# A change to a kernel

A Trainium2 kernel in raw Bass. Each change is traced through the code before it is run; then its result is given, and at the end why.

## The inputs

From the reference program:

~~~python
D_MODEL = 1024
BATCH = 1
SEQ = 512
DEPTH = 1
D_MIX = D_MODEL
ATTN_WIDTH = D_MIX // 2
SSM_WIDTH = D_MIX - ATTN_WIDTH
QK_NOPE_DIM = 128
QK_ROPE_DIM = 64
V_HEAD_DIM = 128
N_ATTN_HEADS = ATTN_WIDTH // V_HEAD_DIM
Q_RANK = D_MODEL // 4
KV_RANK = D_MODEL // 8
ROPE_THETA = 10000.0
Q_BLOCK = 128
SSM_GROUP_CH = 16
SSM_GROUPS = SSM_WIDTH // SSM_GROUP_CH
SSM_STATE = 64
DT_MIN = 1e-3
DT_MAX = 1e-1
EPS = 1e-6
SPLITS = (Q_RANK, KV_RANK, QK_ROPE_DIM, ATTN_WIDTH, SSM_WIDTH, SSM_WIDTH)
D_IN = sum(SPLITS)
DEPTH_2 = 2
HEAD_DIM = 64
N_NSA_HEADS = 8
N_NSA_KV = 2
NSA_GROUP = N_NSA_HEADS // N_NSA_KV
N_FOX_HEADS = 8
MIX_WIDTH = (N_NSA_HEADS + N_FOX_HEADS) * HEAD_DIM
N_BRANCH = 3
CMP_LEN = 32
CMP_STRIDE = 16
CMP_HIDDEN = 256
SEL_BLOCK = 64
SEL_TOPK = 16
WINDOW = 512
SEL_Q_BLOCK = 32
ROPE_THETA_2 = 500000.0
ROPE_DIMS = HEAD_DIM // 4
D_FF = 4 * D_MODEL
NORM_EPS = 1e-6
NEG_INF = -1e30
FORCED_SCORE = 1e4
NSA_Q_COLS = N_NSA_HEADS * HEAD_DIM
def setup_inputs(seed=0):
    out = dict(first_inputs(seed))
    for name, value in second_inputs(seed + 1).items():
        if name != "x":
            out[name + "_2"] = value
    return out
def setup_inputs(seed=0):
    import zlib
    import numpy as np
    out = dict(_drawn_inputs(seed))
    spreads = {}
    factors = {'s5_lam_re': 200.0,
     'b_glu': 8.0,
     'b_nsa_gate_2': 36.326,
     'cmp_pos_k_2': 8.0,
     'cmp_b1_k_2': 64.0,
     'cmp_b2_k_2': 200.0,
     'cmp_b1_v_2': 8.0,
     'cmp_b2_v_2': 6.528,
     's5_lam_im': 24.896,
     's5_log_dt': 26.168,
     's5_b_re': 34.376,
     's5_b_im': 34.432,
     's5_c_re': 34.008,
     's5_c_im': 34.472}
    for name, (base, spread) in spreads.items():
        noise = np.random.default_rng([zlib.crc32(name.encode()), seed]).standard_normal(out[name].shape)
        drawn = base * np.exp(spread * noise) if base else spread * noise
        out[name] = __import__('jax').numpy.asarray(drawn.astype(out[name].dtype))
    for name, factor in factors.items():
        out[name] = (out[name] * factor).astype(out[name].dtype)
    return out
~~~

## The kernel

This version passes the check below. Parts that the changes do not touch are left out, as marked.

~~~python
from contextlib import ExitStack
from collections import namedtuple
import numpy as np
import concourse.bass as bass
from concourse import mybir
F32 = mybir.dt.float32
F32R = mybir.dt.float32r
I32 = mybir.dt.int32
ALU = mybir.AluOpType
ACT = mybir.ActivationFunctionType
AX_X = mybir.AxisListType.X
P = 128
SEQ = 512
D = 1024
T = SEQ // P
KD = D // P
EPS = 1e-6
Q_RANK, KV_RANK, ROPE1 = 256, 128, 64
H1, NOPE, VD = 4, 128, 128
WIDE = 512
G, CH, ST = 32, 16, 64
L = 8
NC = SEQ // L
NQ, GQ = 4, 8
SCALE1 = float(NOPE + ROPE1) ** -0.5
DEPTH = 2
HD = 64
NH, KVG = 8, 2
CMP_LEN, CMP_STRIDE, CMP_HID = 32, 16, 256
NCMP = (SEQ - CMP_LEN) // CMP_STRIDE + 1
LP = CMP_LEN // 2
DFF = 4 * D
NF = DFF // P
SCALE2 = float(HD) ** -0.5
C_Q, C_KC, C_VC, C_KS, C_VS, C_KW, C_VW, C_GATE, C_FQ, C_FK, C_FV, C_FF = [
    int(v) for v in np.cumsum([0, 512, 128, 128, 128, 128, 128, 128, 24, 512, 512, 512])]
NGATE = 24
IN2 = C_FF + 8
BIG_NEG = 1e30
NS = 8
NPJ, NPM = 24, 6
FG, NG = 8, NF // 8
J_OUT, J_MLP = NPJ, NPJ + KD
NST = 6
# ... lines 45 to 51 stand in the diff
    if f < 4:
        return J_MLP + f
    if f >= 4 * NST + 4:
        return J_LATE + f - 4 * NST - 4
    d, r = divmod(f - 4, 4)
    return J_MLP + 4 + 12 * d + (0, 5, 8, 11)[r]
def step_number(n):
    return J_MLP + 4 + 12 * (n // 4) + (1, 3, 6, 9)[n % 4]
def relu_number(f):
    return 5 * (f // 2) + f % 2 + 1 if f < F_PLAIN else 5 * NPAIR + f - F_PLAIN + 1
A11, A12, A22, S1, S2, S3, S4 = range(7)
B11, B21, B22, T1, T3, T2, T4 = range(7)
PRODUCTS = ((A11, B11), (A12, B21), (A22, T4), (S4, B22), (S1, T1), (S2, T2), (S3, T3))
NU, NU2 = 96, 48
ROWS = 128
def rope_table_2():
    half = HD // 4 // 2
    inv = np.float32(500000.0) ** (-np.arange(half, dtype=np.float32) * np.float32(2.0) / np.float32(HD // 4))
    ang = np.arange(SEQ, dtype=np.float32)[None, :] * inv.astype(np.float32)[:, None]
    c = np.ones((HD, SEQ), np.float32)
    s = np.zeros((HD, SEQ), np.float32)
    c[:half], c[half:2 * half] = np.cos(ang), np.cos(ang)
    s[:half], s[half:2 * half] = -np.sin(ang), np.sin(ang)
    return np.concatenate([c, c]), np.concatenate([s, s])
def swap_matrix(block, half, sign=1.0):
    m = np.zeros((P, P), np.float32)
    for b in range(0, P, block):
        for r in range(half):
            m[b + half + r, b + r] = 1.0
            m[b + r, b + half + r] = sign
    return m
def constants():
    q = np.arange(P)
    tri = np.zeros((P, SEQ), np.float32)
    tri[:, SEQ - P:] = np.where(q[None, :] <= q[:, None], 0.0, BIG_NEG)
    tok = np.arange(SEQ).reshape(T, P).T
    end = np.full(32, 10 ** 6)
    end[:NCMP] = np.arange(NCMP) * CMP_STRIDE + CMP_LEN - 1
# ... lines 90 to 146 left out
def build(nc, a, out, first=True, second=True):
    names = (
# ... lines 149 to 156 left out
        "mixT_hi mixT_lo up_ps u_act u_pool prod t_sum z_sum down mlp_sum "
# ... lines 158 to 160 left out
    with ExitStack() as ctx:
        sem = namedtuple("Semaphores", names)(*[ctx.enter_context(nc.semaphore("s_" + n)) for n in names])
# ... lines 163 to 194 left out
        BIG = sb("BIG", BIGW)
# ... lines 196 to 213 left out
        U_ALL = [BIG[:, n:n + 1792] for n in (4096, 5888, 26368)]
        A21_ = carve(3584, 2, 256)
# ... lines 216 to 250 left out
        def step_done(l, n):
            return 7 * (NSTEP * l + n + 1)
# ... lines 253 to 262 left out
        if second:
            for l in range(DEPTH):
# ... lines 265 to 285 left out
                def up_unit(f):
                    colblock(f"up{f}_{l}", a["w_up_2"][l], P * f, P, sem.up_ps, NF * l + f + 1)
# ... lines 288 to 303 left out
                for f in range(4 * NST + 5, NF):
                    up_unit(f)
                for half in range(2):
                    for i in range(4):
                        f = F_PLAIN + 2 * i
# ... lines 309 to 361 left out
        def split_lo(eng, l, j):
            u, hi, lo, whole = parts_of(l, j)
            eng.wait_ge(sem.w_hi, NSPLIT * l + j + 1)
            nc.vector.tensor_tensor(lo, whole, hi.bitcast(F32), ALU.subtract).then_inc(sem.w_lo, 1)
# ... lines 366 to 370 left out
            u = by_name[f"up{f}_{l}"]
            hi = WH_MLP[f] if f < 4 else UP_HI[f % 2]
            return u, hi[:], WR_R[:, u.slot, :], WR[:, u.slot, :]
        def up_hi(act, l, f):
            u, hi, lo, whole = up_parts(l, f)
            act.wait_ge(wring[u.slot], u.landed)
            if f == 5:
                act.wait_ge(sem.post_y, 8 * (B1 + 2 * l + 1))
            elif f >= 6:
                act.wait_ge(sem.up_ps, NF * l + f - 1)
            nc.scalar.activation(hi, whole, ACT.Copy).then_inc(sem.w_hi, 1)
        def up_lo(dve, l, f):
            u, hi, lo, whole = up_parts(l, f)
            dve.wait_ge(sem.w_hi, NSPLIT * l + up_number(f) + 1)
            nc.vector.tensor_tensor(lo, whole, hi.bitcast(F32), ALU.subtract).then_inc(sem.w_lo, 1)
        def down_parts(l, i):
            u = by_name[f"dn{i}_{l}"]
            return u, WH_MLP[i % 4][:], WR_R[:, u.slot, :], WR[:, u.slot, :]
        def down_hi(act, l, i):
            u, hi, lo, whole = down_parts(l, i)
            act.wait_ge(wring[u.slot], u.landed)
            if i < 4:
                act.wait_ge(sem.prod, step_done(l, NSTEP - 1))
            else:
                act.wait_ge(sem.down, down_count(l, 0, i - 4))
            nc.scalar.activation(hi, whole, ACT.Copy).then_inc(sem.w_hi, 1)
        def down_lo(dve, l, i):
            u, hi, lo, whole = down_parts(l, i)
            dve.wait_ge(sem.w_hi, NSPLIT * l + J_DOWN + i + 1)
            nc.vector.tensor_tensor(lo, whole, hi.bitcast(F32), ALU.subtract).then_inc(sem.w_lo, 1)
        def set_free(queue, l, n):
            if n < 2:
                queue.wait_ge(sem.up_ps, NF * l + 2 * n + 2)
            else:
                queue.wait_ge(sem.prod, step_done(l, n - 2))
        def step_hi(act, l, n):
            u, i = by_name[f"st{n}_{l}"], n % 2
            act.wait_ge(wring[u.slot], u.landed)
# ... lines 409 to 415 stand in the diff
            dve.wait_ge(wring[u.slot], u.landed)
            set_free(dve, l, n)
            b = WR[:, u.slot, :].rearrange("p (b c) -> p b c", c=256)
            dve_link(nc.vector.tensor_tensor(t[:, 0:512].rearrange("p (b c) -> p b c", c=256), b[:, 1::2, :], b[:, 0:2, :], ALU.subtract))
            dve_link(nc.vector.tensor_tensor(t[:, 512:768], b[:, 3, :], t[:, 0:256], ALU.subtract))
# ... lines 421 to 427 stand in the diff
                .then_inc(sem.w_lo, 1)
        def step_lo_sums(dve, l, n):
            i = n % 2
            dve.wait_ge(sem.w_hi, NSPLIT * l + step_number(n) + 2)
            nc.vector.tensor_tensor(WH_MLP[2 * i][:], T_ALL[i], WH_MLP[2 * i + 1][:].bitcast(F32), ALU.subtract).then_inc(sem.w_lo, 1)
        def step_right(l, n, b):
            u, i = by_name[f"st{n}_{l}"], n % 2
            if b == B11:
                return H11[i][:], WR_R[:, u.slot, 0:256]
            if b in (B21, B22):
                c = 256 * (b - B21)
                return H2[i][:, c:c + 256], WR_R[:, u.slot, 512 + c:768 + c]
            c = 256 * (b - T1)
            return WH_MLP[2 * i + 1][:, c:c + 256], WH_MLP[2 * i][:, c:c + 256]
        def product(out_, w, x, start, stop):
            nc.tensor.matmul(out_, w[0], x[0], start=start, stop=False)
            nc.tensor.matmul(out_, w[0], x[1], start=False, stop=False)
            return nc.tensor.matmul(out_, w[1], x[0], start=False, stop=stop)
        def norm_square(act, v, t, ready):
            act.wait_ge(*ready)
            if v or t:
                act.wait_ge(sem.sq, T * v + t)
            if v and t == 0:
                act.wait_ge(sem.rstd, T * v)
            nc.scalar.activation(junk if v else BIG[:, 6144:6144 + D], X[:, t, :], ACT.Square, accum_out=ss[:, t:t + 1]).then_inc(sem.sq, 1)
        def norm_rstd(pool, v, t):
            pool.wait_ge(sem.sq, T * v + t + 1)
            if v:
                pool.wait_ge(sem.xn, T * (v - 1) + t + 1)
            pool_link(nc.gpsimd.tensor_scalar(ms[:, t:t + 1], ss[:, t:t + 1], 1.0 / D, EPS, ALU.mult, ALU.add))
            nc.gpsimd.tensor_tensor(rstd[:, t:t + 1], ms[:, t:t + 1], neghalf[:, 0:1], ALU.pow).then_inc(sem.rstd, 1)
        def norm_scale(dve, v, t):
            dve.wait_ge(sem.rstd, T * v + t + 1)
            if T * v + t >= 2:
                dve.wait_ge(sem.xT, 2 * (T * v + t - 1))
            nc.vector.tensor_scalar(xn[:, t % 2, :], X[:, t, :], rstd[:, t:t + 1], None, ALU.mult).then_inc(sem.xn, 1)
        def norm_bank(v, t, half):
# ... lines 465 to 506 left out
        def norm_lo(pool, v, low, t):
            for i in (2 * t, 2 * t + 1):
                hi, lo, whole = norm_parts(low, i)
                pool.wait_ge(sem.x_hi, 8 * (v - 1) + i + 1)
                nc.gpsimd.tensor_tensor(lo, whole, hi.bitcast(F32), ALU.subtract).then_inc(sem.hT, 1)
# ... lines 512 to 530 left out
        def post_factor(pool, w, t):
# ... lines 532 to 534 left out
            pool_link(nc.gpsimd.tensor_tensor(pms[:, t:t + 1], pss[:, t, 0:1], pss[:, t, 1:2], ALU.add))
            pool_link(nc.gpsimd.tensor_scalar(pms[:, t:t + 1], pms[:, t:t + 1], 1.0 / D, EPS, ALU.mult, ALU.add))
# ... lines 537 to 545 left out
        def post_add(dve, w, t):
            dve.wait_ge(sem.post_rstd, T * w + t + 1)
            dve.wait_ge(sem.post_y, 8 * w + order_of(w).index((t, 1)) + 1)
            nc.vector.scalar_tensor_tensor(X[:, t, :], Y[:, t, :], prstd[:, t:t + 1], X[:, t, :],
                                           ALU.mult, ALU.add).then_inc(sem.x_new, 1)
# ... lines 551 to 615 left out
        def dve_link(ins, eng=nc.vector):
            chains["dve"] += 1
            ins.then_inc(sem.dve_chain, 1)
            eng.wait_ge(sem.dve_chain, chains["dve"])
        def pool_link(ins, eng=nc.gpsimd):
            chains["pool"] += 1
            ins.then_inc(sem.pool_chain, 1)
            eng.wait_ge(sem.pool_chain, chains["pool"])
# ... lines 624 to 854 left out
        def s5_pe_taps(pe, q):
# ... lines 856 to 858 left out
            for b in range(2):
                for part in range(3):
                    for j in range(4):
# ... lines 862 to 864 left out
                        if part == 0:
                            last = nc.tensor.matmul(lo, BB[:, GQ + g, :], M3[:, GQ + g, CH:NK * CH], start=True, stop=True)
                        elif part == 1:
# ... lines 868 to 872 left out
        def s5_pe_outputs(pe, q):
# ... lines 874 to 877 left out
            for j in range(GQ // 2):
                for part in range(3):
                    for i in range(2):
                        g = 2 * j + i
                        y = ps[5][NC * i:NC * i + NC, P * j:P * j + P]
                        if part == 0:
                            last = nc.tensor.matmul(y, UT[:, GQ * q + g, :], TT[:, g, :], start=True, stop=True)
                        elif part == 1:
# ... lines 886 to 1014 left out
        def reduce_angle(x, t1, t2):
            dve_link(TS(t1, x, 1.0 / TWO_PI, ROUND, ALU.mult, ALU.add))
            dve_link(TS(t1, t1, ROUND, None, ALU.subtract))
            for part in (PI2_A, PI2_B, PI2_C):
                dve_link(nc.vector.scalar_tensor_tensor(x, t1, -part, x, ALU.mult, ALU.add))
# ... lines 1020 to 1022 left out
            return TS(t2, t2, -1.0, float(np.float32(np.pi / 2)), ALU.mult, ALU.add)
        def cmul(out_c, out_s, ac, as_, bc, bs, t1, t2):
# ... lines 1025 to 1028 left out
            TT2(out_c, out_c, t1, ALU.subtract)
            dve_link(TT2(out_s, out_s, t2, ALU.add))
        def one_params(dve):
# ... lines 1032 to 1045 left out
            dve_link(TS(T1, T1, 1.0, None, ALU.subtract))
# ... lines 1047 to 1050 left out
            dve_link(TT2(CRE, CRE, T2, ALU.add))
            dve_link(TT2(CIM, CIM, T1, ALU.subtract))
            dve_link(TT2(T1, LR, LR, ALU.mult))
            dve_link(TT2(DEN, LI, LI, ALU.mult))
            dve_link(TT2(DEN, DEN, T1, ALU.add))
# ... lines 1056 to 1074 left out
            for n in range(5):
# ... lines 1076 to 1078 left out
                dve_link(TS(WP[:, 0, n + 1, :], TMP[:, 0:DG], -2.0, 1.0, ALU.mult, ALU.add))
# ... lines 1080 to 1110 left out
        def s5_weights(dve, q):
# ... lines 1112 to 1122 left out
            TT2(four(BB), four(BB), t, ALU.add)
            dve_link(TT2(four(BW), four(BW), t2, ALU.subtract))
# ... lines 1125 to 1132 left out
        def s5_inputs(q, d):
# ... lines 1134 to 1141 left out
            return TT2(M1[:, b_, :].rearrange("p g n -> p (g n)"), M1[:, b_, :].rearrange("p g n -> p (g n)"),
                       TMP[:, 0:GQ * P], ALU.add)
# ... lines 1144 to 1151 left out
        def s5_powers(q, d):
# ... lines 1153 to 1161 left out
            return TT2(M3[:, b_, :].rearrange("p g n -> p (g n)"), M3[:, b_, :].rearrange("p g n -> p (g n)"),
                       TMP[:, 0:GQ * NK * CH], ALU.add)
        def s5_main(dve, q):
# ... lines 1165 to 1168 left out
            def turn_back(d):
# ... lines 1170 to 1173 left out
                TT2(states(d), states(d), turned(d), ALU.add).then_inc(sem.turned, 1)
                dve.wait_ge(sem.turned, 4 * q + d + 1)
            def scans(d):
                for g in range(GQ):
                    dg = G * d + GQ * q + g
                    last = nc.vector.tensor_tensor_scan(SA[:, GQ * d + g, :], DECAY[:, dg:dg + 1].to_broadcast([P, NC]),
                                                        SV[:, GQ * d + g, 1 - d:NC + 1 - d], 0.0, ALU.mult, ALU.add)
# ... lines 1181 to 1190 left out
            TT2(KT[:, :, P - CH:P], KT[:, :, P - CH:P], DK, ALU.add).then_inc(sem.taps, 1)
            for d in range(2):
# ... lines 1193 to 1196 left out
                TT2(rotated(d), rotated(d), turned(d), ALU.subtract).then_inc(sem.turned, 1)
                dve.wait_ge(sem.turned, 4 * q + d + 3)
            nc.vector.tensor_copy(DK[:, 0, 0:1], DK[:, 0, 0:1]).then_inc(sem.state, 1)
        def one_dve(dve):
# ... lines 1201 to 1224 left out
            for h in range(H1):
                dve.wait_ge(sem.score_hi, h + 1)
                nc.vector.scalar_tensor_tensor(QN_LO[:, h, :], ps[h][:], -SCALE1, QN_R[:, h, :].bitcast(F32), ALU.mult, ALU.subtract)\
# ... lines 1228 to 1231 left out
            for h in range(H1):
                dve.wait_ge(sem.score_hi, H1 + h + 1)
                TT2(KN_LO[h], ps[h][:], KN_R[:, h, :].bitcast(F32), ALU.subtract).then_inc(sem.score_lo, 1)
            def rope_lo(r):
                if r == 0:
                    dve.wait_ge(sem.score_hi, 2 * H1 + 1)
                    TT2(KR_HL[:, 1, :], KRT, KR_HL[:, 0, :].bitcast(F32), ALU.subtract).then_inc(sem.score_lo, 1)
                    return
                for i in range(2):
                    h, half, other = 2 * r - 2 + i, slice(64 * i, 64 * i + 64), slice(64 - 64 * i, 128 - 64 * i)
                    dve.wait_ge(sem.score_hi, 2 * H1 + 2 + h)
                    TT2(QS[other, h, :], QR[half, r - 1, :], QS[half, h, :].bitcast(F32), ALU.subtract).then_inc(sem.score_lo, 1)
            for r in range(3):
# ... lines 1245 to 1249 left out
                TT2(raw, ROT[:, r % 2, :], ps[b][:], ALU.add).then_inc(sem.rope_done, 1)
# ... lines 1251 to 1257 left out
            for m in range(T):
# ... lines 1259 to 1263 left out
                TT2(GTMP[:, m % 2, :], ps[4 + m][:], BGLU, ALU.add).then_inc(sem.glu_x, 1)
# ... lines 1265 to 1502 left out
        def one_pool(pool):
            for t in range(T):
                norm_rstd(pool, 0, t)
            def za(m):
                pool.wait_ge(sem.za_sq, m + 1)
                pool_link(nc.gpsimd.tensor_scalar(zms[:, 0:1], zss[:, 0:1], 1.0 / Q_RANK, EPS, ALU.mult, ALU.add))
                pool_link(nc.gpsimd.tensor_scalar(zms[:, 1:2], zss[:, 1:2], 1.0 / KV_RANK, EPS, ALU.mult, ALU.add))
# ... lines 1510 to 1512 left out
            for o in range(2):
                for m in range(T):
                    pool.wait_ge(sem.mixer_sq, T * o + m + 1)
                    pool_link(nc.gpsimd.tensor_scalar(ams[:, m:m + 1], ass[:, o, m:m + 1], 1.0 / WIDE, EPS, ALU.mult, ALU.add))
# ... lines 1517 to 1541 left out
        def two_pe(pe, l):
# ... lines 1543 to 1727 left out
                if 0 <= u - 4 < NU2:
                    values(u - 4)
            for e, (t, half) in enumerate(MIX_ORDER):
                if e == 1:
                    pe.wait_ge(sem.o_sb, NH * (l + 1))
                out_product(e, 5 if e == 4 else 0, KD).then_inc(sem.out_ps, 1)
                if e == 4:
                    norm_transpose(pe, v + 1, 0)
                if e == 5:
                    norm_transpose(pe, v + 1, 1)
            def up(f, tok=slice(0, SEQ)):
                pe.wait_ge(sem.w_lo, NSPLIT * l + up_number(f) + 1)
                _, hi, lo, _ = up_parts(l, f)
                for k in range(KD):
                    last = product(ps[UP_BANK[f]][:, tok], [v[:, P * k:P * k + P] for v in (hi, lo)],
                                   [v[:, k, tok] for v in (HT_R, HL_MLP[1])], k == 0, k == KD - 1)
                return last
            def whole_up(f):
                if f in (4, 5):
                    pe.wait_ge(sem.u_act, N_ACT * l + relu_number(0 if f == 4 else 4))
                elif f >= 4 * NST + 5:
                    pe.wait_ge(sem.u_act, N_ACT * l + relu_number(f - 3))
                else:
                    d, r = divmod(f - 6, 4)
                    if r == 0 or r == 3:
                        pe.wait_ge(sem.u_act, N_ACT * l + relu_number(f - 1))
                    else:
                        pe.wait_ge(sem.z_sum, z_count(l, d, 1, r - 1))
                up(f).then_inc(sem.up_ps, 1)
            def product_bank_free(d, sweep, q):
                if sweep:
                    pe.wait_ge(sem.z_sum, z_count(l, d, 0, q))
                elif d == 0 and q >= 4:
                    pe.wait_ge(sem.u_act, N_ACT * l + relu_number(q - 3))
                elif d and q < 5:
                    pe.wait_ge(sem.z_sum, z_count(l, d - 1, 1, q + 2))
                elif d:
# ... lines 1765 to 1771 stand in the diff
                        product_bank_free(d, sweep, q)
# ... lines 1773 to 1779 stand in the diff
                        x = [v[:, c:c + P] for v in (U_HI[p % 3], U_LO[p % 3])]
                        out_ = ps[product_bank(d, q)][:, 256 * t:256 * t + 256]
                        nc.tensor.matmul(out_, x[0], w[0], start=(i == 0 and t == 0), stop=False, skip_group_check=True)
                        nc.tensor.matmul(out_, x[0], w[1], start=False, stop=False, skip_group_check=True)
                        last = nc.tensor.matmul(out_, x[1], w[0], start=False, stop=(i == 1), skip_group_check=True)
                    last.then_inc(sem.prod, 1)
            for step in range(8):
                half, i = divmod(step, 4)
                if step in (1, 2):
                    norm_transpose(pe, v + 1, step + 1)
                pe.wait_ge(sem.hT, 8 * (v + 1) + 4 * half + 4)
                last = up(i, slice(256 * half, 256 * half + 256))
                if half:
                    last.then_inc(sem.up_ps, 1)
            whole_up(4)
            for d in range(NST):
                strassen_step(d, 0, 0)
                strassen_step(d, 0, 1)
                whole_up(4 * d + 5)
                strassen_step(d, 1, 0)
                strassen_step(d, 1, 1)
                for f in range(4 * d + 6, 4 * d + 9):
                    whole_up(f)
            for f in range(4 * NST + 5, NF):
                whole_up(f)
            def down_right(i, half):
                pe.wait_ge(sem.w_lo, NSPLIT * l + J_DOWN + 4 * half + i // 2 + 1)
                _, hi, lo, _ = down_parts(l, 4 * half + i // 2)
# ... lines 1808 to 1814 stand in the diff
                    last = product(ps[in_bank(t, 0)][:], x, w, i == 0, i == FG - 1)
                if i % 2:
                    last.then_inc(sem.down, 1)
            pe.wait_ge(sem.u_act, N_ACT * (l + 1))
            for t in range(T):
                for i in range(FG):
                    w = down_right(i, 1)
                    x = [v[:, i, P * t:P * t + P] for v in (uT_hi, uT_lo)]
                    last = product(ps[in_bank(t, 1)][:], x, w, i == 0, i == FG - 1)
                last.then_inc(sem.down, 1)
                if l + 1 < DEPTH and t >= 2:
                    norm_transpose(pe, v + 2, t - 2)
        BANKS = (0, 1, 2, 3, 5, 6, 7, 4)
        def product_bank(d, q):
            return BANKS[(2 * d + q) % 8]
        UP_BANK = [4, 5, 6, 7, 4]
        for d in range(NST):
            UP_BANK += [BANKS[(2 * d + 7) % 8]] + [BANKS[(2 * d + 7 + i) % 8] for i in range(3)]
        UP_BANK += UP_BANK[-3:]
        def z_count(l, d, sweep, q):
            return 14 * NST * l + 14 * d + 7 * sweep + q + 1
        def two_act(act, l, post_gain):
            v = 1 + 2 * l
            w0 = B1 + 2 * l
            for j in range(4, 8):
                split_hi(act, l, j)
            post_gain(w0, a["g_post_mix_2"][l:l + 1, :])
            def copy(dst, src, scale=1.0):
                return nc.scalar.activation(dst, src, ACT.Copy, scale=scale)
            def evacuate(n):
                act.wait_ge(sem.proj, NPJ * l + n + 1)
                src = proj_bank(n)
                if n < 4:
                    copy(vn[:, n, :], src[:, 0:256])
                    last = copy(gf[:, n, :], src[:, 256:288])
                elif n < 6:
                    for g in range(KVG):
                        mine = src[HD * g:HD * g + HD, :]
# ... lines 1853 to 1902 left out
                evacuate(n)
                if n >= 12:
                    split_hi(act, l, n + 4)
            for n in range(16, 24):
                evacuate(n)
                if n < 20:
                    split_hi(act, l, n + 4)
                if n - 16 < T:
                    cmp_exp(n - 16)
                if n == 16:
                    act.wait_ge(sem.ff_cum, 2 * (l + 1))
                    act.wait_ge(sem.aug_ones, l + 1)
                    act.dma_start(fk[HD:HD + 1, :, :], ffc[:]).then_inc(sem.ff_rows, 16)
                    act.dma_start(fq[HD + 1:HD + 2, :, :], ffz[:]).then_inc(sem.ff_rows, 16)
            def mix_hi(k):
                act.wait_ge(sem.o_sb, NH * l + k + 1)
                copy(HT_R[:, k, :], HL_MIX[0][:, k, :]).then_inc(sem.mixT_hi, 1)
            for u in range(NU2 + 4):
                z = u - 3
                if 0 <= z < NU2 and z % 2:
                    act.wait_ge(sem.pT_ps, NU * l + 2 * z + 2)
                    if z >= 2:
                        act.wait_ge(sem.o_ps, NU2 * l + z - 1)
                    w = P * (t_of(z) + 1)
                    copy(PT[:, 2:4, 0:w], psum[:, 4:6, 0:w]).then_inc(sem.pT_act, 1)
                if u < NU2:
                    w = P * (t_of(u) + 1)
                    for o in range(2):
                        act.wait_ge(sem.s_masked, NU * l + 2 * u + o + 1)
                        if u >= 3:
                            act.wait_ge(sem.pT_ps, NU * l + 2 * (u - 3) + o + 1)
                        i = 2 * (u % 2) + o
                        nc.scalar.activation(PR[u % 3][:, o, 0:w], s_bank(u, o)[:, 0:w], ACT.Exp, bias=mn[:, i:i + 1],
                                             scale=-1.0, accum_out=rs[:, 2 * u + o:2 * u + o + 1]).then_inc(sem.s_exp, 1)
                if u in MIX_HI:
                    mix_hi(MIX_HI.index(u))
                if u in OUT_SPLITS:
                    split_hi(act, l, J_OUT + OUT_SPLITS.index(u))
# ... lines 1941 to 1951 stand in the diff
                p = f // 2
                act.wait_ge(sem.u_act, N_ACT * l + relu_number(f))
                if f % 2:
# ... lines 1955 to 1961 stand in the diff
                nc.scalar.activation(A21_[:, p % 2, :], r[:, 256:512], ACT.Square)
            def pair_hi(p):
# ... lines 1964 to 1970 stand in the diff
                if d == 0:
                    up_hi(act, l, c)
                    unit_done(0)
                    unit_done(1)
                    pair_hi(0)
                    step_hi(act, l, 0)
                    pair_hi_sums(0)
                    unit_done(2)
                else:
                    unit_done(b - 1)
                    up_hi(act, l, c)
                    step_hi(act, l, 4 * d)
                unit_done(b)
                pair_hi(2 * d + 1)
                step_hi(act, l, 4 * d + 1)
                pair_hi_sums(2 * d + 1)
                up_hi(act, l, c + 1)
                unit_done(c)
                step_hi(act, l, 4 * d + 2)
                up_hi(act, l, c + 2)
                step_hi(act, l, 4 * d + 3)
                unit_done(c + 1)
                if d + 1 < NST:
                    pair_hi(2 * d + 2)
                up_hi(act, l, c + 3)
                if d + 1 < NST:
                    pair_hi_sums(2 * d + 2)
            for f in range(F_PLAIN + 2, NF):
                unit_done(f)
                if f + 2 < NF:
                    up_hi(act, l, f + 2)
                else:
                    down_hi(act, l, 2 * (f + 2 - NF))
                    down_hi(act, l, 2 * (f + 2 - NF) + 1)
            post_gain(w0 + 1, a["g_post_mlp_2"][l:l + 1, :])
            for i in range(4, 8):
                down_hi(act, l, i)
# ... lines 2008 to 2033 left out
        def two_dve(dve, l):
# ... lines 2035 to 2038 left out
            def rotate(m):
# ... lines 2040 to 2042 left out
                if m < 2:
                    dst = (ksT, kwT)[m]
                    for g in range(KVG):
                        for o in range(2):
                            a_, b_ = slice(HD * g, HD * g + HD), slice(HD * o, HD * o + HD)
                            last = nc.vector.tensor_tensor(dst[b_, g, :], rcos[a_, m % 2, :], rsin[a_, m % 2, :], ALU.add)
                else:
                    last = nc.vector.tensor_tensor(qrT[:, m - 2, :], rcos[:, m % 2, :], rsin[:, m % 2, :], ALU.add)
# ... lines 2051 to 2056 left out
            def compressed():
                dve.wait_ge(sem.kc_ps, l + 1)
                for o in range(2):
                    r = slice(HD * o, HD * o + HD)
                    last = nc.vector.tensor_scalar(kcBD[r, :, o, 0:NCMP], ps[6][r, 0:2 * NCMP].rearrange("p (g n) -> p g n", g=KVG),
                                                   cols[r, R_B2K + l:R_B2K + l + 1], None, ALU.add)
                last.then_inc(sem.kc, 1)
                dve.wait_ge(sem.vc_ps, l + 1)
                for i in range(4):
                    r = slice(32 * i, 32 * i + 32)
                    last = nc.vector.tensor_tensor(vBD[r, :, i, :], ps[7][r, 0:P].rearrange("p (g d) -> p g d", g=KVG),
                                                   b2v[r, l, None, :].to_broadcast([32, KVG, HD]), ALU.add)
                last.then_inc(sem.vc, 1)
            def cmp_softmax(t):
# ... lines 2071 to 2073 left out
                dve_link(nc.vector.tensor_tensor(CS, ps[4][:, 0:256].rearrange("p (h n) -> p h n", n=32),
                                                 cmask[:, t, None, :].to_broadcast([P, NH, 32]), ALU.add))
                dve_link(nc.vector.tensor_reduce(cmn[:], CS, AX_X, ALU.min))
                nc.vector.tensor_tensor(CS, cmn[:, :, None].to_broadcast([P, NH, 32]), CS, ALU.subtract)\
# ... lines 2078 to 2080 left out
                dve_link(nc.vector.tensor_reduce(csum[:], pv, AX_X, ALU.add))
# ... lines 2082 to 2094 left out
            nc.vector.tensor_tensor(gx[:], gf[:, :, 0:NGATE], gbias[:, l, None, :].to_broadcast([P, T, NGATE]), ALU.add)\
# ... lines 2096 to 2099 left out
            nc.vector.tensor_scalar(ffz[:], ps[7][0:8, :], cols[0:8, R_BF + l:R_BF + l + 1], None, ALU.add)\
                .then_inc(sem.ff_z, 1)
            dve.wait_ge(sem.gate_e, l + 1)
            dve_link(nc.vector.tensor_scalar(gx[:], gx[:], 1.0, None, ALU.add))
            nc.vector.reciprocal(gate[:], gx[:]).then_inc(sem.gate, 1)
            dve.wait_ge(sem.ff_part, 3 * l + 3)
            dve_link(nc.vector.scalar_tensor_tensor(ffz[:], ffz[:], 0.0, ffm[:], ALU.min, ALU.subtract))
            nc.vector.tensor_tensor_scan(ffc[:], ones[0:8, 0:1].to_broadcast([8, SEQ]), ffz[:], 0.0, ALU.mult, ALU.add).then_inc(sem.ff_cum, 1)
# ... lines 2108 to 2132 left out
            def masked_least(u, o):
# ... lines 2134 to 2137 left out
                nc.vector.tensor_tensor_reduce(s_bank(u, o)[:, 0:w], s_bank(u, o)[:, 0:w], tri[:, SEQ - w:SEQ], 1.0,
                                               3.0e38, ALU.add, ALU.min, mn[:, i:i + 1]).then_inc(sem.s_masked, 1)
# ... lines 2140 to 2142 left out
                    dve.wait_ge(sem.o_ps, NU2 * l + z - 1)
                w = P * (t_of(z) + 1)
                nc.vector.tensor_copy(PT[:, 0:2, 0:w], psum[:, 4:6, 0:w]).then_inc(sem.pT_dve, 1)
            def one_over_sum(u):
                dve.wait_ge(sem.s_exp, NU * l + 2 * u + 2)
                if u >= 3:
                    dve.wait_ge(sem.p_scaled, NU * l + 2 * (u - 3) + 2)
                nc.vector.reciprocal(rg[:, u % 3, 0:2], rs[:, 2 * u:2 * u + 2]).then_inc(sem.p_factor, 1)
            def mixed_rows(group):
                dve.wait_ge(sem.o_ps, NU2 * l + last_unit(group) + 1)
                dst, src = HL_MIX[0][:, group, :], o_bank(group)[:]
                if group < NH // 2:
                    nc.vector.tensor_tensor(dst, src, CO[:, group, :], ALU.add).then_inc(sem.o_sb, 1)
                else:
                    nc.vector.tensor_copy(dst, src).then_inc(sem.o_sb, 1)
            for u in range(NU2 + 5):
                if u < NU2:
                    masked_least(u, 0)
                if 0 <= u - 3 < NU2 and (u - 3) % 2 == 0:
                    turned_even(u - 3)
                if u < NU2:
                    masked_least(u, 1)
                if 0 <= u - 1 < NU2:
                    one_over_sum(u - 1)
                for group in range(NH):
                    if u == last_unit(group) + 5:
                        mixed_rows(group)
                if u - 1 in OUT_SPLITS:
                    split_lo(dve, l, J_OUT + OUT_SPLITS.index(u - 1))
            split_lo(dve, l, J_MLP - 1)
            mix_to_norm_dve(dve, w0, HL_MLP, lambda i: up_lo(dve, l, i))
            def collect(d, sweep, products):
                for q in products:
                    dve.wait_ge(sem.prod, step_done(l, 4 * d + 2 * sweep) + q + 1)
                    src = ps[product_bank(d, q)][:].rearrange("p (t c) -> p t c", t=2)
                    z = Z[q][:, :, 256 * sweep:256 * sweep + 256]
                    if d == 0:
                        nc.vector.tensor_copy(z, src).then_inc(sem.z_sum, 1)
# ... lines 2181 to 2191 stand in the diff
                step_lo(dve, l, 4 * d + 1)
                step_lo_sums(dve, l, 4 * d + 1)
                up_lo(dve, l, 4 * d + 5)
                step_sums(dve, l, 4 * d + 2)
                collect(d, 0, (0, 1))
                step_lo(dve, l, 4 * d + 2)
                collect(d, 0, (2, 3))
                step_lo_sums(dve, l, 4 * d + 2)
                collect(d, 0, (4, 5, 6))
                up_lo(dve, l, 4 * d + 6)
                step_sums(dve, l, 4 * d + 3)
                step_lo(dve, l, 4 * d + 3)
                step_lo_sums(dve, l, 4 * d + 3)
                up_lo(dve, l, 4 * d + 7)
            collect(NST - 1, 1, range(7))
            dve.wait_ge(sem.z_sum, z_count(l, NST - 1, 1, 6))
            plus = lambda i, j: nc.vector.tensor_tensor(Z[i], Z[i], Z[j], ALU.add)
            plus(1, 0)
            plus(3, 4)
            dve_link(plus(5, 0))
            plus(3, 5)
            up_lo(dve, l, F_PLAIN + 4)
            dve_link(plus(6, 5))
            up_lo(dve, l, F_PLAIN + 5)
            dve_link(plus(2, 6))
            up_lo(dve, l, F_PLAIN + 6)
            dve_link(plus(4, 6))
            up_lo(dve, l, F_PLAIN + 7)
            for i in range(8):
                down_lo(dve, l, i)
                if i == 5:
                    add_outputs(dve, l, 0, range(T))
            w = w0 + 1
            for e in range(4):
                post_gained(dve, w, e)
            if l + 1 == DEPTH:
                for t in range(T):
                    add_outputs(dve, l, 1, [t])
# ... lines 2230 to 2256 left out
        def add_outputs(dve, l, half, tiles):
            for t in tiles:
                dve.wait_ge(sem.down, down_count(l, half, t if half else 3))
                bank, y = ps[in_bank(t, half)][:], Y[:, t, 512 * half:512 * half + 512]
                nc.vector.tensor_tensor(bank, bank, y, ALU.add).then_inc(sem.mlp_sum, 1)
        def two_pool(pool, l):
            v = 1 + 2 * l
            w0 = B1 + 2 * l
            for i in range(2):
                pool.wait_ge(sem.proj_sb, NPJ * l + 5 + i)
                r0 = R_POS + 32 * i + LP * l
                for g in range(KVG):
                    src = window(X2[i], g)
                    last = nc.gpsimd.tensor_tensor(E[i][:, :, NCMP * g:NCMP * g + NCMP], src,
                                                   cols[:, r0:r0 + LP, None].to_broadcast([P, LP, NCMP]), ALU.add)
                last.then_inc(sem.cmp_E, 1)
            for m in range(NPM):
                pool.wait_ge(sem.proj_sb, NPJ * l + 7 + m)
                if m >= 2:
                    pool.wait_ge(sem.rot, NPM * l + m - 1)
                src = kraw[:, m, :] if m < 2 else qT[:, m - 2, :]
                nc.gpsimd.tensor_tensor(rcos[:, m % 2, :], src, cos2[:], ALU.mult).then_inc(sem.rot_cos, 1)
            pool.wait_ge(sem.proj, NPJ * l + 16)
            pool.wait_ge(sem.rot_cos, NPM * (l + 1))
            nc.gpsimd.memset(fq[HD:HD + 2, :, :], 1.0)
            nc.gpsimd.memset(fk[HD:HD + 2, :, :], 1.0).then_inc(sem.aug_ones, 1)
            pool.wait_ge(sem.aug_ones, l + 1)
            def scale_unit(u):
                kind, j = PAIRS[u // 4]
                t = t_of(u)
                pool.wait_ge(sem.p_factor, NU2 * l + u + 1)
                w = P * (t + 1)
                for o in range(2):
                    i = 3 * (2 * j + o) + (1 if kind == "sel" else 2)
                    g = ones[:, 0:1] if kind == "fox" else gate[:, t, i:i + 1]
                    nc.gpsimd.tensor_scalar(PR[u % 3][:, o, 0:w], PR[u % 3][:, o, 0:w], rg[:, u % 3, o:o + 1], g, ALU.mult, ALU.mult)\
                        .then_inc(sem.p_scaled, 1)
            def mix_lo(k):
                pool.wait_ge(sem.mixT_hi, KD * l + k + 1)
                nc.gpsimd.tensor_tensor(HL_MIX[1][:, k, :], HL_MIX[0][:, k, :], HT_R[:, k, :].bitcast(F32), ALU.subtract)\
                    .then_inc(sem.mixT_lo, 1)
            for u in range(NU2):
                scale_unit(u)
                if u in MIX_LO:
                    mix_lo(MIX_LO.index(u))
            for k in range(len(MIX_LO), KD):
# ... lines 2303 to 2316 stand in the diff
            for f in range(F_PLAIN, NF):
                pool.wait_ge(sem.u_act, N_ACT * l + relu_number(f))
                r, i = relu[f % 2], f - F_PLAIN
                pool_link(nc.gpsimd.tensor_tensor(r, r, r, ALU.mult))
                pool.wait_ge(sem.prod, step_done(l, 19 if i < 3 else NSTEP - 1))
                pool_link(nc.gpsimd.tensor_copy(uT_hi[:, i, :], r))
                nc.gpsimd.tensor_tensor(uT_lo[:, i, :], r, uT_hi[:, i, :].bitcast(F32), ALU.subtract).then_inc(sem.u_pool, 1)
            if l + 1 == DEPTH:
                for t in range(T):
                    post_factor(pool, w0 + 1, t)
                return
            post_factor(pool, w0 + 1, 0)
            norm_rstd(pool, v + 2, 0)
            post_factor(pool, w0 + 1, 1)
            norm_rstd(pool, v + 2, 1)
            post_factor(pool, w0 + 1, 2)
            norm_lo(pool, v + 2, HL_IN, 0)
            norm_rstd(pool, v + 2, 2)
            post_factor(pool, w0 + 1, 3)
            norm_lo(pool, v + 2, HL_IN, 1)
            norm_rstd(pool, v + 2, 3)
            norm_lo(pool, v + 2, HL_IN, 2)
            norm_lo(pool, v + 2, HL_IN, 3)
        def window(x2, g):
            v = x2[:, g, 0:SEQ]
            ap = [list(d) for d in v.ap]
            return bass.AP(v.tensor, v.offset, [ap[0], [2, LP], [CMP_STRIDE, NCMP]])
        OUT_SPLITS = [38, 39, 41, 42, 44, 45, 47]
        MIX_HI = [14, 22, 30, 37, 43, 46, 50]
        MIX_LO = [16, 24, 32, 39, 45]
        s_bank = lambda u, o: ps[2 * (u % 2) + o]
        o_bank = lambda group: ps[6 + group % 2]
        vectors1, vectors2 = [], []
        if first:
            vectors1 += [(R_PRE1, a["pre_norm_g"][0]), (R_QN, a["q_norm_g"][0]), (R_KVN, a["kv_norm_g"][0]),
                        (R_AO, a["attn_out_g"][0]), (R_SO, a["ssm_out_g"][0])]
        for l in range(DEPTH):
            vectors2 += [(R_NORM + 16 * l, a["g_pre_mix_2"][l]), (R_NORM + 16 * l + 8, a["g_pre_mlp_2"][l]),
# ... lines 2355 to 2518 left out
~~~

## The check

Each version is built for the chip and then run in the instruction-level simulator with its race detector on. The run must end, and the outputs must be finite and agree with the reference within bounds. A version can fail by a data race, a semaphore race, a deadlock, NaN or inf, wrong values, a read of memory that it has not written, or a refusal by the build. The simulator fills memory that was never written with NaN and refuses most reads of bytes that still belong to an earlier tile.

## Change 1, to the kernel above

~~~diff
--- before.py
+++ after.py
@@ -45,7 +45,8 @@
 NSTEP = 4 * NST
 NPAIR = 2 * NST
 F_PLAIN = 2 * NPAIR
-N_ACT, N_POOL = 5 * NPAIR + NF - F_PLAIN, 3 * NPAIR + NF - F_PLAIN
+N_ACT, N_POOL = 5 * NPAIR + NF - F_PLAIN, 3 * NPAIR - 1 + NF - F_PLAIN
+N_SUM = NSTEP + 1
 J_LATE, J_DOWN = J_MLP + 4 + 12 * NST, J_MLP + 8 + 12 * NST
 NSPLIT = J_DOWN + 8
 def up_number(f):
@@ -409,7 +410,7 @@
             set_free(act, l, n)
             nc.scalar.activation(H11[i][:], WR[:, u.slot, 0:256], ACT.Copy)
             nc.scalar.activation(H2[i][:], WR[:, u.slot, 512:1024], ACT.Copy).then_inc(sem.w_hi, 1)
-            act.wait_ge(sem.t_sum, NSTEP * l + n + 1)
+            act.wait_ge(sem.t_sum, N_SUM * l + (n + 2 if n else 1))
             nc.scalar.activation(WH_MLP[2 * i + 1][:], T_ALL[i], ACT.Copy).then_inc(sem.w_hi, 1)
         def step_sums(dve, l, n):
             u, t = by_name[f"st{n}_{l}"], T_ALL[n % 2]
@@ -421,7 +422,7 @@
             nc.vector.tensor_tensor(t[:, 768:1024], b[:, 2, :], t[:, 512:768], ALU.subtract).then_inc(sem.t_sum, 1)
         def step_lo(dve, l, n):
             u, i = by_name[f"st{n}_{l}"], n % 2
-            dve.wait_ge(sem.t_sum, NSTEP * l + n + 1)
+            dve.wait_ge(sem.t_sum, N_SUM * l + (n + 2 if n else 1))
             dve.wait_ge(sem.w_hi, NSPLIT * l + step_number(n) + 1)
             nc.vector.tensor_tensor(WR_R[:, u.slot, 0:256], WR[:, u.slot, 0:256], H11[i][:].bitcast(F32), ALU.subtract)
             nc.vector.tensor_tensor(WR_R[:, u.slot, 512:1024], WR[:, u.slot, 512:1024], H2[i][:].bitcast(F32), ALU.subtract)\
@@ -1765,7 +1766,7 @@
                     pe.wait_ge(sem.u_act, N_ACT * l + relu_number(4 * d + q - 3))
             def strassen_step(d, sweep, i):
                 n, p = 4 * d + 2 * sweep + i, 2 * d + i
-                pe.wait_ge(sem.u_pool, N_POOL * l + 3 * p + 2)
+                pe.wait_ge(sem.u_pool, N_POOL * l + 3 * p + 1)
                 pe.wait_ge(sem.w_lo, NSPLIT * l + step_number(n) + 1)
                 for q, (left, right) in enumerate(PRODUCTS):
                     if i == 0:
@@ -1773,7 +1774,7 @@
                     if q == 2:
                         pe.wait_ge(sem.w_lo, NSPLIT * l + step_number(n) + 2)
                     if q == 3:
-                        pe.wait_ge(sem.u_pool, N_POOL * l + 3 * p + 3)
+                        pe.wait_ge(sem.u_pool, N_POOL * l + 3 * p + 2)
                     w = step_right(l, n, right)
                     for t in range(2):
                         c = 256 * left + P * t
@@ -1808,7 +1809,7 @@
                 return [v[:, 512 * (i % 2):512 * (i % 2) + 512] for v in (hi, lo)]
             pe.wait_ge(sem.z_sum, z_count(l, NST - 1, 1, 6))
             for i in range(FG):
-                pe.wait_ge(sem.u_pool, N_POOL * l + 3 * NPAIR + i + 1)
+                pe.wait_ge(sem.u_pool, N_POOL * l + 3 * NPAIR + i)
                 w = down_right(i, 0)
                 for t in range(T):
                     x = [v[:, i, P * t:P * t + P] for v in (uT_hi, uT_lo)]
@@ -1941,11 +1942,16 @@
             split_hi(act, l, J_OUT + 7)
             mix_hi(KD - 1)
             mix_to_norm_act(act, w0, mixed(B1 + l), HL_MLP, lambda i: up_hi(act, l, i))
+            def pair_summed(act, p):
+                if p == 0:
+                    act.wait_ge(sem.t_sum, N_SUM * l + 2)
+                else:
+                    act.wait_ge(sem.u_pool, N_POOL * l + 3 * p)
             def unit_done(f):
                 act.wait_ge(sem.up_ps, NF * l + f + 1)
                 r = relu[f % 2]
                 if f >= F_PLAIN + 2:
-                    act.wait_ge(sem.u_pool, N_POOL * l + 3 * NPAIR + f - F_PLAIN - 1)
+                    act.wait_ge(sem.u_pool, N_POOL * l + 3 * NPAIR + f - F_PLAIN - 2)
                 nc.scalar.activation(r, ps[UP_BANK[f]][:], ACT.Relu).then_inc(sem.u_act, 1)
                 if f >= F_PLAIN:
                     return
@@ -1955,7 +1961,7 @@
                     nc.scalar.activation(U_ALL[p % 3][:, 256:768], r, ACT.Square).then_inc(sem.u_act, 1)
                     return
                 if p >= 2:
-                    act.wait_ge(sem.u_pool, N_POOL * l + 3 * (p - 2) + 1)
+                    pair_summed(act, p - 2)
                 if p >= 3:
                     act.wait_ge(sem.prod, step_done(l, 4 * ((p - 3) // 2) + 2 + (p - 3) % 2))
                 nc.scalar.activation(U_ALL[p % 3][:, 0:256], r[:, 0:256], ACT.Square)
@@ -1964,7 +1970,7 @@
                 act.wait_ge(sem.u_act, N_ACT * l + 5 * p + 3)
                 nc.scalar.activation(U_HI[p % 3][:, 0:768], U_ALL[p % 3][:, 0:768], ACT.Copy).then_inc(sem.u_act, 1)
             def pair_hi_sums(p):
-                act.wait_ge(sem.u_pool, N_POOL * l + 3 * p + 1)
+                pair_summed(act, p)
                 nc.scalar.activation(U_HI[p % 3][:, 768:1792], U_ALL[p % 3][:, 768:1792], ACT.Copy).then_inc(sem.u_act, 1)
             for d in range(NST):
                 c, b = 4 * d + 4, 4 * d + 3
@@ -2181,11 +2187,20 @@
                     else:
                         dve.wait_ge(sem.z_sum, z_count(l, d - 1, sweep, q))
                         nc.vector.tensor_tensor(z, src, z, ALU.add).then_inc(sem.z_sum, 1)
+            def first_pair_sums():
+                part = lambda i: U_ALL[0][:, 256 * i:256 * i + 256]
+                dve.wait_ge(sem.u_act, N_ACT * l + 3)
+                dve_link(nc.vector.tensor_tensor(part(S1), A21_[:, 0, :], part(A22), ALU.add))
+                dve_link(nc.vector.tensor_tensor(part(S2), part(S1), part(A11), ALU.subtract))
+                nc.vector.tensor_tensor(part(S3), part(A11), A21_[:, 0, :], ALU.subtract)
+                nc.vector.tensor_tensor(part(S4), part(A12), part(S2), ALU.subtract).then_inc(sem.t_sum, 1)
             for d in range(NST):
                 if d:
                     collect(d - 1, 1, range(7))
                 up_lo(dve, l, 4 * d + 4)
                 step_sums(dve, l, 4 * d)
+                if d == 0:
+                    first_pair_sums()
                 step_lo(dve, l, 4 * d)
                 step_lo_sums(dve, l, 4 * d)
                 step_sums(dve, l, 4 * d + 1)
@@ -2303,14 +2318,17 @@
                 mix_lo(k)
             mix_to_norm_pool(pool, w0, HL_MLP)
             for p in range(NPAIR):
-                part = lambda i: U_ALL[p % 3][:, 256 * i:256 * i + 256]
-                pool.wait_ge(sem.u_act, N_ACT * l + 5 * p + 3)
-                pool_link(nc.gpsimd.tensor_tensor(part(S1), A21_[:, p % 2, :], part(A22), ALU.add))
-                pool_link(nc.gpsimd.tensor_tensor(part(S2), part(S1), part(A11), ALU.subtract))
-                nc.gpsimd.tensor_tensor(part(S3), part(A11), A21_[:, p % 2, :], ALU.subtract)
-                nc.gpsimd.tensor_tensor(part(S4), part(A12), part(S2), ALU.subtract).then_inc(sem.u_pool, 1)
-                pool.wait_ge(sem.u_pool, N_POOL * l + 3 * p + 1)
+                if p:
+                    part = lambda i: U_ALL[p % 3][:, 256 * i:256 * i + 256]
+                    pool.wait_ge(sem.u_act, N_ACT * l + 5 * p + 3)
+                    pool_link(nc.gpsimd.tensor_tensor(part(S1), A21_[:, p % 2, :], part(A22), ALU.add))
+                    pool_link(nc.gpsimd.tensor_tensor(part(S2), part(S1), part(A11), ALU.subtract))
+                    nc.gpsimd.tensor_tensor(part(S3), part(A11), A21_[:, p % 2, :], ALU.subtract)
+                    nc.gpsimd.tensor_tensor(part(S4), part(A12), part(S2), ALU.subtract).then_inc(sem.u_pool, 1)
+                    pool.wait_ge(sem.u_pool, N_POOL * l + 3 * p)
                 for n, cols_ in enumerate((slice(0, 768), slice(768, 1792))):
+                    if p == 0:
+                        pool.wait_ge(sem.t_sum, N_SUM * l + 2)
                     pool.wait_ge(sem.u_act, N_ACT * l + 5 * p + 4 + n)
                     nc.gpsimd.tensor_tensor(U_LO[p % 3][:, cols_], U_ALL[p % 3][:, cols_], U_HI[p % 3][:, cols_].bitcast(F32),
                                             ALU.subtract).then_inc(sem.u_pool, 1)
~~~

### Trace

1. The hunks in order.
 - Constants: `N_POOL` loses 1; `N_SUM = NSTEP + 1` is new.
 - `step_hi`, `step_lo`: the `t_sum` waits become `N_SUM * l + (n + 2 if n else 1)`.
 - `strassen_step`: `u_pool` waits drop from 3p+2 and 3p+3 to 3p+1 and 3p+2.
 - First half of down: the `u_pool` wait drops by 1.
 - ACT: new `pair_summed`; it replaces the `u_pool` waits before `A21_` reuse and in `pair_hi_sums`; the plain `relu` wait drops by 1.
 - DVE: new `first_pair_sums`, called in d=0 between `step_sums(0)` and `step_lo(0)`; it writes `U_ALL[0][:, 768:1792]`, reads `A21_[:, 0, :]`, and increments `t_sum`.
 - Pool: skips the four sums for p=0 and waits on `t_sum` before the p=0 low parts.

2. Count of `t_sum`. NST is 6, so NSTEP is 24 and `N_SUM` is 25. In layer 0, `step_sums(0)` gives 1, `first_pair_sums` gives 2, `step_sums(1)` gives 3, and step n gives n+2; step 23 gives 25. In layer 1 step 0 gives 26 = 25+1, the pair 27, step 1 gives 28. The waits ask 1 for n=0, 3 for n=1, 25 for n=23: each names its own producer. Only DVE increments in the printed code, and VectorE is strict FIFO, as the Trainium skill states in its PSUM page, so no wait can be met by a later increment in place of an earlier one.

3. Count of `u_pool`. NPAIR is 12, F_PLAIN 24, NF 32. Pair 0 now gives two increments: 1 and 2. Pair 1 gives sums 3, low parts 4 and 5. Pair p gives 3p, 3p+1, 3p+2; pair 11 ends at 35. Plain unit i then gives 36+i, the last 43. `N_POOL` = 36-1+8 = 43, which agrees.
 - PE: 3p+1 for the first low part (p=0: 1; p=1: 4; p=11: 34) and 3p+2 for q=3. Both match.
 - Down: `3 * NPAIR + i` is 36+i, matching plain unit i.
 - `unit_done(f)` with f=26 asks 36, which is plain unit 24, the earlier user of `relu[0]`; f=31 asks 41, unit 29. Matches.
 - Pool's own wait after the sums, 3p, matches, as does `pair_summed` for p≥1.

4. The reads of `first_pair_sums`. Does `u_act` ≥ `N_ACT * l + 3` cover A11, A12, A22 and A21? `relu_number(0)` is 1 and `relu_number(1)` is 2. `unit_done(0)` puts squares into `U_ALL[0][:, 0:256]` and `A21_[:, 0, :]` without an increment; `unit_done(1)` squares into 256:768 and increments to 3. ACT is also FIFO, so 3 covers all. A22 is columns 512:768, inside that write. This is the same threshold as the removed Pool wait.

5. Inside the four instructions. S1 is linked before S2 reads it; S2 is linked before S4 reads it. S3 has no increment of its own and writes 1536-wide-offset neighbours: S1 at 768, S2 at 1024, S3 at 1280, S4 at 1536, so S3 is 1280:1536, correcting the phrase just used; S4 is 1536:1792. They do not overlap. `t_sum` rides on S4, behind S3 on the strict FIFO queue; `step_lo` relies on the same shape, its first subtract unincremented before the second increments `w_lo`. Operands are SBUF fp32 over all 128 partitions with two tensor inputs starting in one quadrant: legal for VectorE. `part`, `S1`.. and `A21_` are module or build names in scope.

6. Could the sums overwrite bytes that Pool previously protected? `U_ALL[0]` is `BIG[:, 4096:5888]`, and its other tenants are in left-out lines. Earlier Pool work ends with `norm_lo` incrementing `hT`, as far as printed; PE waits `hT` to 8*(v+1)+4*half+4, with half=1 the full count, before `up_ps` rises in steps 4 to 7; ACT waits `up_ps`; DVE waits `u_act` 3. So prior Pool instructions up to that last `norm_lo` are ordered before the DVE writes, in layer 1 too, including layer 0's Pool reads of `U_ALL[0]`. The same chain covers `pair_hi_sums(0)` writing `U_HI[0][:, 768:1792]`, which formerly hung on Pool.

7. Does the longer DVE stream deadlock? DVE at d=0: `up_lo(4)`, `step_sums(0)` (needs `up_ps` 2), `first_pair_sums` (needs `u_act` 3), `step_lo(0)`. ACT: `up_hi(4)`, `unit_done(0)`, `unit_done(1)` (gives 3), `pair_hi(0)` (4), `step_hi(0)` (needs `t_sum` 1, already produced ahead of the pair sums), `pair_hi_sums(0)` (needs 2). `u_act` 3 needs `up_ps` 1 and 2, which need the first four `up_lo`, issued inside `mix_to_norm_dve` before this loop. Nothing that DVE must still issue stands ahead of `u_act` 3. The chain advances.

8. Pool at p=0. It waits `t_sum` 2, then `u_act` 4 for columns 0:768 and 5 for 768:1792. `u_act` 5 comes from `pair_hi_sums(0)`, after `t_sum` 2. The source sums and the high copies both exist before the subtraction. Removed waits: `u_act` 3, implied by 4, and the self-wait on the sums, replaced by `t_sum` 2. `part` is undefined in that trip but also unused.

9. Reuse of the buffers. `A21_` slot 0 is rewritten by `unit_done(4)`, behind `pair_summed(act, 0)`: `t_sum` 2, after S1 and S3 have read it. Slot 1 at pair 3 waits `u_pool` 3, pair 1's sums. Slot 0 again at pair 4 waits 6, pair 2's sums. `U_ALL[0]` is rewritten by `unit_done(6)` behind `prod` of step 2, which needed `u_pool` 1 and 2, which needed `t_sum` 2. Pool's own sums for pair 3 wait `u_act` 18, after ACT has passed `t_sum` 2. Every reuse is ordered after DVE's work.

10. Do other waits use the altered counters? Left-out lines could name `u_pool` or `t_sum`; the printed ones are all consistent. The plain Pool loop waits on `u_act` and `prod`, unchanged.

11. Weighing: both recounts close for first, middle and last trips and across layers. The riskiest new access is DVE's write to `U_ALL[0][:, 768:1792]`; it closes through `dve.wait_ge(sem.u_act, N_ACT * l + 3)` with the `hT` chain behind it, and its readers through `t_sum` at `N_SUM * l + 2`. The version is expected to pass, with left-out waits the remaining doubt.

Verdict before the run: it passes the check (chance of passing: 90 in 100).

### Result

The version passed the check. It also gave the right result on a Trainium2 chip.

## Why change 1 passed

A near version failed with a data race:

~~~text
RaceCondition: Single-core race (core 0)
WRITE(U_LO0_54) without proper synchronization with prior op READ(BIG) which is DVE instruction #966, but this WRITE is only synchronized with DVE instructions through #960.
Prior Instruction I-16335 : DVE TensorTensor wait:S[s_dve_chain]>=169 out=[dt.float32@BIG_set+5120:[[28672, 128], [1, 256]]] in=[dt.float32@BIG_set+4864:[[28672, 128], [1, 256]], dt.float32@BIG_set+4096:[[28672, 128], [1, 256]]] op=AluOpType.subtract  update:S[s_dve_chain]++1
[cut]
~~~

From that version to this one:

~~~diff
--- before.py
+++ after.py
@@ -2328,5 +2328,5 @@
                     pool.wait_ge(sem.u_pool, N_POOL * l + 3 * p)
                 for n, cols_ in enumerate((slice(0, 768), slice(768, 1792))):
-                    if p == 0 and n == 1:
+                    if p == 0:
                         pool.wait_ge(sem.t_sum, N_SUM * l + 2)
                     pool.wait_ge(sem.u_act, N_ACT * l + 5 * p + 4 + n)
~~~

The easiest place to break is Pool's first low part of pair 0, the trip n=0 on columns 0:768. DVE's sums write none of those columns, so a wait there looks unnecessary. But the message reports a Pool write to `U_LO0_54` conflicting with a DVE read of `BIG`.

That read is S2 of `first_pair_sums`: output 5120 = 4096 + 1024, inputs 4864 (S1) and 4096 (A11). The reported conflict means that `U_LO[0]` shares bytes with what that instruction reads. The `U_LO` declaration is left out; with `U_ALL[0]` at 4096 and columns 0:768 written, the shared bytes would be A11, overwritten in place.

In the near version `if p == 0 and n == 1:` left n=0 with only the wait for `u_act` 4, which `pair_hi(0)` supplies before the DVE sums need have run. Pool was therefore ordered only through DVE #960, and the read is #966.

This version's `if p == 0:` puts `pool.wait_ge(sem.t_sum, N_SUM * l + 2)` before both trips. The increment rides on S4, the last sum, behind S2 and S3 on the VectorE queue. Before the change Pool made the sums itself and waited on its own `u_pool` count before either low part.

The deciding rule, from the message: a write must be ordered after an earlier read of the same bytes.

The trace in hindsight. Step 5 calls `part` a module or build name, but it is a lambda local to `first_pair_sums`; it is in scope there all the same. Step 8 decided the outcome: it places `t_sum` 2 before both of Pool's pair 0 trips, and its counts hold (`u_act` 4 from `pair_hi(0)`, 5 from `pair_hi_sums(0)`).

It justified the wait only by the sums existing before they are read. For n=0 the need is the reverse: DVE must finish reading A11, A12 and A22 before Pool overwrites columns 0:768. Step 11 accordingly named DVE's write to 768:1792 as the riskiest access and missed the one the near run exposes.

Step 6 rested on left-out lines for the neighbouring tenants of `BIG` and Pool's last earlier work, step 7 for `mix_to_norm_dve`, step 10 for unseen waits. The pass settles these doubts for the simulator run, and the chip gave the right result.

To carry over. When part of a chain of sums moves to another engine, check each later in-place write by the old engine against the moved reads, including slices that the moved instructions only read. A wait that covers the moved instructions on those bytes, directly or through another engine, such as one on the last moved instruction, must stand before the first such write.
